# Two-layer transformer trunk with attention, feed-forward, gated linear recurrence and routed experts

A Trainium2 kernel in Tile, and a series of changes to it. Each change is traced through the code, then its result is given.

The kernel keeps 256 tokens in `x` and runs attention, a dense feed-forward, a gated linear recurrence and a mixture of eight experts, with the float32 operands of the large matmuls split into a high and a low F32R part for TensorE. A `Stream` fetches weight pages through five `raws` slots and through loans of idle buffers, and splits them into `whi`/`wlo` pairs that `ws.next` hands out in plan order. The expert part walks `MOE_PHASES` (gate, up and down phases of units 0 to 7), while gathers, rank maps and the final preload run as generators in `moe.tasks` between weight pieces. PSUM is divided into four `B` banks, `y0`, `y1` and two `t` banks. Dependencies between instructions are tracked per tile, and a tile waits for a free slot of its tag at its first write.

## The inputs

The reference program's inputs, by name, type and shape:

~~~text
x: float32 [1, 256, 1024]
c: float32 [1, 1024]
w_ada: float32 [2, 1024, 6144]
b_ada: float32 [2, 6144]
norm_g: float32 [2, 4, 1024]
attn_w_in: float32 [1, 1024, 3080]
fox_b_f: float32 [1, 8]
attn_w_out: float32 [1, 1024, 1024]
ffn_w_gate: float32 [1, 1024, 2816]
ffn_w_up: float32 [1, 1024, 2816]
ffn_w_down: float32 [1, 2816, 1024]
lru_w_in: float32 [1, 1024, 2560]
lru_conv_w: float32 [1, 4, 1280]
lru_conv_b: float32 [1, 1280]
lru_w_a: float32 [1, 10, 128, 128]
lru_b_a: float32 [1, 1280]
lru_w_x: float32 [1, 10, 128, 128]
lru_b_x: float32 [1, 1280]
lru_lambda: float32 [1, 1280]
lru_w_out: float32 [1, 1280, 1024]
moe_w_router: float32 [1, 1024, 8]
moe_b_router: float32 [1, 8]
moe_w_gate: float32 [1, 8, 1024, 3584]
moe_w_up: float32 [1, 8, 1024, 3584]
moe_w_down: float32 [1, 8, 3584, 1024]
~~~

## The kernel

This version passes the check below. Parts that the changes do not touch are left out, as marked.

~~~python
from contextlib import ExitStack
import concourse.bass as bass
import concourse.tile as tile
from concourse.bass import ds
from concourse import mybir
from concourse._compat import with_exitstack
F32 = mybir.dt.float32
F32R = mybir.dt.float32r
BF16 = mybir.dt.bfloat16
U32 = mybir.dt.uint32
I32 = mybir.dt.int32
AF = mybir.ActivationFunctionType
ALU = mybir.AluOpType
AX = mybir.AxisListType
PSUM = bass.MemoryType.PSUM
P = 128
D = 1024
S = 256
KT = 8
EPS = 1e-6
NEG = -1.0e30
N_RNN = 10
N_EXP = 8
N_CH = 7
SUB = 1024
WARM = [14, 4, 2]
NRAW = 5
NHL = 8
NHL0 = 6
LENT = 30
PRE = (7, 6, 1)
LENT0 = 12
ONV = (2, 4, 6)
SM_SPEC = [
# ... lines 35 to 39 left out
SM = {}
# ... lines 41 to 43 left out
    _o += _w
SM_COLS = _o
CAPS = [256, 128, 128, 64, 64, 64, 64]
def phases(chunks):
    out, prev = [], None
    for u, c in chunks:
        out += [(u, c, 0), (u, c, 1)]
        if prev:
            out.append((*prev, 2))
        prev = (u, c)
    return out + [(*prev, 2)]
def moe_phases():
    chunks = [(4 + k // N_CH, k % N_CH) for k in range(4 * N_CH)]
    out = phases([(u, c) for u in (0, 2, 3) for c in range(N_CH)] + chunks)
    for c in range(N_CH):
        k = 3 * c
        spots = [(*chunks[k], 1), (*chunks[k], 2), (*chunks[k + 1], 2)]
        for w in range(3):
            out.insert(out.index(spots[w]) + 1, (1, c, w))
    return out
MOE_PHASES = moe_phases()
def dense_plan():
    def ada(layer, s):
        return [("ada", layer, s, j) for j in range(KT)]
    def mix(main, fill):
        out, nf = [], len(fill) // 2
        nm = len(main) // 2
        done = 0
        for i in range(nm):
            out += main[2 * i:2 * i + 2]
            want = min(nf, -(-(i + 1) * nf * 6 // (nm * 5)))
            while done < want:
                out += fill[2 * done:2 * done + 2]
                done += 1
        return out + fill[2 * done:]
    plan = []
    for i in range(4):
        plan += [("ada", 0, w, 2 * i + j) for w in (1, 0) for j in range(2)]
        plan += [("v", h, i) for h in range(2)]
    att = []
    for h in range(8):
        att += [("q", h), ("k", h)]
    att += [("wo", p) for p in range(8)]
    late = ada(0, 2) + ada(0, 4) + ada(0, 3) + ada(0, 5)
    plan += att[:8] + mix(att[8:16], late[:8]) + mix(att[16:], late[8:])
    ffn = []
    for c in range(6):
# ... lines 91 to 93 left out
        ffn += [("fd", 4 * c + j) for j in range(n)]
    plan += mix(ffn, ada(1, 1) + ada(1, 0) + ada(1, 2) + ada(1, 4) + ada(1, 3))
    lru = []
    for n in range(10):
# ... lines 98 to 100 left out
    lru += [("ax", 2)] + [("lg", n) for n in range(10)] + [("lo", n) for n in range(10)]
    a5 = ada(1, 5)
    plan += lru[:20] + a5[:2] + lru[20:24] + a5[2:4] + lru[24:28]
    plan += a5[4:6] + lru[28:30] + a5[6:] + lru[30:] + [("pad",)]
# ... lines 105 to 107 left out
def trunk_kernel(ctx, tc, xin, cbc, sm_d, at_d, wd, wm, out, stage=9):
    nc = tc.nc
    ctx.enter_context(tc.manual_schedule())
    V, A, T, G, SY = nc.vector, nc.scalar, nc.tensor, nc.gpsimd, nc.sync
    const = ctx.enter_context(tc.tile_pool(name="const", bufs=1))
    raws = ctx.enter_context(tc.tile_pool(name="raws", bufs=NRAW))
    hl = ctx.enter_context(tc.tile_pool(name="hl", bufs=1))
    tmp = ctx.enter_context(tc.tile_pool(name="tmp", bufs=2))
    ps = ctx.enter_context(tc.tile_pool(name="ps", bufs=1, space=PSUM))
    def bank(tag, bufs=1, dt=F32, shape=(P, 512)):
        return ps.tile(list(shape), dt, name=tag, tag=tag, bufs=bufs)
    def wbank():
        return bank("B", 4)
    x = const.tile([P, 2, D], F32, name="x")
    sm = const.tile([P, SM_COLS], F32, name="sm")
    pd = ExitStack()
    poolD = pd.enter_context(tc.tile_pool(name="poolD", bufs=1))
    cond = poolD.tile([P, D], F32, name="cond")
    modc = const.tile([P, 96], F32, name="modc")
    mhalf = const.tile([P, 2], F32, name="mhalf")
    G.memset(mhalf, -0.5)
    def C(name):
        o, w = SM[name]
        return sm[:, o:o + w]
    ident = C("ident")
    class Stream:
        def __init__(s, pages, kinds):
            s.pages, s.kinds = pages, kinds
            s.dma_at = 0
            s.at = 0
            s.raw = {}
            s.ready = []
            s.held = s.live = 0
            s.spare, s.cap, s.act = [], NHL0, True
            s.free, s.used = list(range(NHL)), []
        def load(s):
            while s.dma_at < len(s.pages):
                if s.live < NRAW:
                    make = None
                    tiles = [raws.tile([P, 2 * SUB], F32, name="raw")]
# ... lines 148 to 190 left out
        def pair(s, i, dt=F32, names=("raw", "raw")):
            return [hl.tile([P, SUB], dt, name=n, tag=f"{t}{i}") for n, t in zip(names, ("whi", "wlo"))]
        def lend_pair(s, last, then=None):
            i = s.free.pop()
            s.spare.append((lambda: s.pair(i), last, i, s.free if then is None else then))
        def release(s, n):
            s.held -= n
            s.free += s.used[:n]
            del s.used[:n]
        def fill(s, cap=None, ada=2):
            cap = s.cap if cap is None else cap
            s.load()
# ... lines 203 to 212 left out
        def next(s, want=None):
            while not s.ready:
                s.step()
            hi, lo, kind = s.ready.pop(0)
            assert want is None or kind[0] == want, (kind, want)
            s.held += 1
            return hi, lo, kind
        def done(s, n=1, ada=2):
            s.release(n)
            s.fill(ada=ada)
# ... lines 223 to 229 left out
        def get():
            if r not in regs:
                regs[r] = SY.value_load(regs["perm"][0:1, r:r + 1], min_val=0, max_val=N_EXP - 1)
            return wm[ds(regs[r], 1), i]
# ... lines 234 to 241 left out
    def mods(layer, which):
        o = layer * 48 + which * 8
        return modc[:, o:o + 8], C("ada_b")[:, o:o + 8]
    def norm_g(layer, i):
        o = (layer * 4 + i) * 8
        return C("norm_g")[:, o:o + 8]
    def pre_mod(layer, sc, sh, gi, ab=None, c=slice(0, 8)):
        a, b = ab or [const.tile([P, 8], F32, name=n, bufs=1) for n in ("modA", "modB")]
# ... lines 250 to 257 left out
    def gate_cols(layer, which, gi):
        g = gcol["g"] = tmp.tile([P, 8], F32, name="gcol", bufs=1)
        m, bias = mods(layer, which)
        V.tensor_tensor(g, m, bias, op=ALU.add)
        V.tensor_tensor(g, g, norm_g(layer, gi), op=ALU.mult)
    def gate_steps(pool, tag):
        g = gcol["g"]
        grow = rows["g"] = pool.tile([P, D], F32, name="grow", tag=tag, bufs=1)
        for h in range(2):
            b = wbank()
            for k in range(4):
                T.matmul(b[:, k * P:(k + 1) * P], g[:, h * 4 + k:h * 4 + k + 1].to_broadcast([P, P]),
                         ident, start=True, stop=True)
                yield
            A.activation(grow[:, h * 512:(h + 1) * 512], b, AF.Copy)
    def gate_rows():
        for _ in gate_steps(const, "grow"):
            pass
    def rstd(parts):
        v = tmp.tile([P, 1], F32, name="var", bufs=4)
        V.scalar_tensor_tensor(v, parts[:, 0:1], EPS, parts[:, 1:2], op0=ALU.add, op1=ALU.add)
        r = tmp.tile([P, 1], F32, name="rstd", bufs=4)
        G.tensor_tensor(r, v, mhalf[:, 0:1], op=ALU.pow)
        return r
    def sumsq(src_halves):
        parts = tmp.tile([P, 2], F32, name="parts", bufs=4)
        for h in range(2):
            sq = tmp.tile([P, 512], BF16, name="sq", bufs=1)
            A.activation(sq, src_halves[h], AF.Square, scale=1.0 / 32, accum_out=parts[:, h:h + 1])
        return parts
    def new_xs():
        return const.tile([P, 2, D], F32, name="xs", tag="xs", bufs=1)
# ... lines 290 to 295 left out
    def post_norm(tt, y):
        r = rstd(sumsq(y))
        yg = tmp.tile([P, D], F32, name="yg", bufs=1)
# ... lines 299 to 308 left out
    def split(hi, lo, v32, act=False):
        if act:
            A.activation(hi, v32, AF.Copy)
        else:
            V.tensor_copy(hi, v32)
        V.tensor_tensor(lo, v32, hi.bitcast(F32), op=ALU.subtract)
    def new_hT():
        return [const.tile([P, KT, S], F32R, name=n, tag=n, bufs=1) for n in ("hThi", "hTlo")]
    def make_hT(banks, a, b, pool, hT, ks=range(KT), act=False):
        for k in ks:
            v32 = pool.tile([P, S], F32, name="v32", bufs=2)
            A.activation(v32, banks[k // 2][:, (k % 2) * 256:(k % 2) * 256 + 256], AF.Identity,
                         scale=a[:, k:k + 1], bias=b[:, k:k + 1])
            split(hT[0][:, k], hT[1][:, k], v32, act)
        return hT
# ... lines 324 to 327 left out
    def wstat(o, w, hi, lo):
        wh, wl, _ = w
        for k in range(KT):
            c = slice(k * P, (k + 1) * P)
            mm3(o, wh[:, c], wl[:, c], hi[:, k], lo[:, k], k == 0, k == KT - 1)
    def y_banks():
        return [[bank("y0"), bank("y1")], [bank("t", 2), bank("t", 2)]]
    def down(Y, tt, yh, yl, w, start, stop):
        for h in range(2):
            c = slice(h * 512, (h + 1) * 512)
            mm3(Y[tt][h], yh, yl, w[0][:, c], w[1][:, c], start, stop)
# ... lines 339 to 341 left out
    def finish(Y, last, nxt):
        for tt in range(2):
            for h in range(2):
                c = slice(h * 512, (h + 1) * 512)
                for i, (w, yh, yl, st) in enumerate(last):
                    mm3(Y[tt][h], yh(tt), yl(tt), w[0][:, c], w[1][:, c], st, i == len(last) - 1)
        for tt in range(2):
            post_norm(tt, Y[tt])
        if not nxt:
            return None, None
        rs = []
        xs, banks = new_xs(), [wbank() for _ in range(4)]
        warm(banks[3], last[-1][0][0], WARM[0])
        for tt in range(2):
            rs.append(pre_norm(tt, xs))
            transposes(xs, tt, banks)
        return banks, rs
    def store():
        SY.dma_start(out.rearrange("(t p) d -> p t d", p=P), x)
    pa = ExitStack()
    poolA = pa.enter_context(tc.tile_pool(name="poolA", bufs=1))
    qk, qk32 = {}, {}
    for j in range(2, 8):
        for kind in "qk":
            qk[kind, j] = [poolA.tile([P, S], F32R, name=f"{kind}{n}{j}") for n in ("hi", "lo")]
    vhi = poolA.tile([P, 2, D], F32R, name="vhi")
    vlo = poolA.tile([P, 2, D], F32R, name="vlo")
    id8 = poolA.tile([8, 8], F32R, name="id8")
    c8h = poolA.tile([8, S], F32R, name="c8h")
    c8l = poolA.tile([8, S], F32R, name="c8l")
    pb = ExitStack()
    poolH = pb.enter_context(tc.tile_pool(name="poolH", bufs=1))
    at = poolH.tile([P, 640], F32, name="at")
# ... lines 375 to 415 left out
    wf_hi = poolH.tile([P, 64], F32R, name="wf_hi")
    wf_lo = poolH.tile([P, 64], F32R, name="wf_lo")
    split(wf_hi, wf_lo, C("wf"))
    V.tensor_copy(id8, ident[:8, :8])
    def rope(kind, j):
# ... lines 421 to 423 left out
        t2 = poolH.tile([P, S], F32, name="rt2", bufs=2)
# ... lines 425 to 428 left out
    s8 = const.tile([P, N_RNN], F32, name="s8")
    s4 = const.tile([P, N_RNN], F32, name="s4")
    def forget():
# ... lines 432 to 435 left out
        z, za, ones8 = [poolH.tile([8, S], F32, name=n) for n in ("fz", "fza", "ones8")]
        e1, e2, e3, msk = [poolH.tile([P, N_RNN], F32, name=n) for n in ("e1", "e2", "e3", "msk")]
# ... lines 438 to 469 left out
    qk01 = const.tile([P, 8, S], F32R, name="qk01", tag="xs", bufs=1)
    for n in range(4):
        qk["qk"[n % 2], n // 2] = qk01[:, 2 * n], qk01[:, 2 * n + 1]
    QA = [0, 0, 1, 1, 1, 0, 1, 1, 1, 2, 2, 1, 1, 1, 1, 1]
    QB = [2, 0, 1, 1, 2, 2, 3, 1, 3, 1]
    QC = [0, 2, 1, 1, 1, 2, 0, 2, 0, 1]
    pend, fox = None, forget()
    for i in range(16):
# ... lines 478 to 481 left out
        if j < 4:
            qk32[kind, j] = poolH.tile([P, S], F32, name="qk32", tag="v32", bufs=2)
# ... lines 484 to 494 left out
    poolB = pb.enter_context(tc.tile_pool(name="poolB", bufs=1))
    mask = C("mask")
    pts = []
    pt4 = const.tile([P, 4, 512], F32R, name="pt4", tag="hThi", bufs=1)
    pr4 = const.tile([P, 4, 384], F32, name="pr4", tag="hTlo", bufs=1)
# ... lines 500 to 504 left out
    def scores(p):
        (qh, ql), (kh, kl) = qk["q", p], qk["k", p]
        mx = poolB.tile([P, 4], F32, name="mx", bufs=2)
        res = []
        for hh in range(2):
            r = slice(hh * 64, hh * 64 + 64)
            sb = wbank()
            for tt in range(2):
                t = slice(tt * P, tt * P + P)
                o = sb[:, tt * S:(tt + 1) * S]
                if p >= 4:
                    head = (p - 4) * 2 + hh
                    one = id8[:, head:head + 1].to_broadcast([8, P])
                    T.matmul(o, one, c8h, start=True, stop=False)
                    T.matmul(o, one, c8l, start=False, stop=False)
                mm3(o, qh[r, t], ql[r, t], kh[r], kl[r], p < 4, True)
            pr = pr4[:, 2 * (p % 2) + hh]
            V.tensor_tensor_reduce(pr[:, :P], sb[:, :P], mask[:, P:], 1.0, -3.0e38, op0=ALU.add,
                                   op1=ALU.max, accum_out=mx[:, hh * 2:hh * 2 + 1])
            V.tensor_tensor_reduce(pr[:, P:], sb[:, S:], mask, 1.0, -3.0e38, op0=ALU.add, op1=ALU.max,
                                   accum_out=mx[:, hh * 2 + 1:hh * 2 + 2])
            res.append(pr)
        V.tensor_scalar(mx, mx, -0.125, None, op0=ALU.mult)
        return res, mx
    def exps(res, mx):
        sums = poolB.tile([P, 4], F32, name="sums", bufs=2)
        for hh in range(2):
            for tt in range(2):
                c = slice(0, P) if tt == 0 else slice(P, 384)
                j = hh * 2 + tt
                A.activation(res[hh][:, c], res[hh][:, c], AF.Exp, scale=0.125, bias=mx[:, j:j + 1],
                             accum_out=sums[:, j:j + 1])
        return sums
    def norms(res, sums):
        for hh in range(2):
            for tt in range(2):
                c = slice(0, P) if tt == 0 else slice(P, 384)
                r = sums[:, hh * 2 + tt:hh * 2 + tt + 1]
                A.activation(res[hh][:, c], res[hh][:, c], AF.Copy, scale=r)
    def turn(p, res):
        for hh in range(2):
# ... lines 546 to 549 left out
            T.transpose(b[:, 2 * P:3 * P], pr[:, 2 * P:3 * P], ident)
            ph, pl = pts[hh]
            A.activation(ph[:, :384], b[:, :384], AF.Copy)
            V.tensor_tensor(pl[:, :384], b[:, :384], ph[:, :384].bitcast(F32), op=ALU.subtract)
    def heads_out(p):
        b = wbank()
        c = slice(p * P, p * P + P)
        for hh in range(2):
            ph, pl = pts[hh]
            for kt in range(2):
                t = slice(kt * 256, kt * 256 + 256)
                mm3(b[:, hh * 256:hh * 256 + 256], vhi[:, kt, c], vlo[:, kt, c], ph[:, t], pl[:, t],
                    kt == 0, kt == 1)
        oh = poolB.tile([P, S], F32R, name="oh", bufs=2)
        ol = poolB.tile([P, S], F32R, name="ol", bufs=2)
        for hh in range(2):
            r = slice(hh * 64, hh * 64 + 64)
            src = b[r, hh * 256:hh * 256 + 256]
            A.activation(oh[r], src, AF.Copy)
        for hh in range(2):
            r = slice(hh * 64, hh * 64 + 64)
# ... lines 571 to 573 left out
    Y = y_banks()
    def o_of(t):
        return lambda tt: t[:, (1 - tt) * P:(2 - tt) * P]
    probs, outs = {}, {}
    for p in range(10):
        if p == 3:
            gate_cols(0, 2, 1)
        if p == 5:
            gate_rows()
        if p < 8:
            res, mx = scores(p)
        if 0 <= p - 1 < 8:
            turn(p - 1, probs.pop(p - 1))
        if p < 8:
            sums = exps(res, mx)
            ws.fill(0, QB[p])
            V.reciprocal(sums, sums)
        if 0 <= p - 2 < 7:
            w = ws.next("wo")
# ... lines 593 to 597 left out
        if p < 8:
            norms(res, sums)
            probs[p] = res
        ws.done(int(0 <= p - 2 < 7), ada=QC[p])
    w = ws.next("wo")
    oh, ol = outs.pop(7)
# ... lines 604 to 611 left out
    pa = ExitStack()
    poolH = pa.enter_context(tc.tile_pool(name="poolF", bufs=1))
    hi, lo = make_hT(banks, ma, mb, poolH, new_hT())
    ws.done(1)
    Y = y_banks()
    for c in range(6):
        n = 4 if c < 5 else 2
        bs = [wbank() for _ in range(n)]
        acts = []
        for j in range(n):
            w = ws.next("fg")
            wstat(bs[j][:, :S], w, hi, lo)
            ws.done()
        for j in range(n):
            w = ws.next("fu")
            wstat(bs[j][:, S:], w, hi, lo)
            sg = poolH.tile([P, S], F32, name="sg", bufs=2)
            A.activation(sg, bs[j][:, :S], AF.Silu)
            a32 = poolH.tile([P, S], F32, name="a32", bufs=2)
            V.tensor_tensor(a32, sg, bs[j][:, S:], op=ALU.mult)
            ah = poolH.tile([P, S], F32R, name="ah", bufs=5)
            al = poolH.tile([P, S], F32R, name="al", bufs=5)
            split(ah, al, a32, True)
            acts.append((ah, al))
            ws.done()
        def part(t):
            return lambda tt: t[:, tt * P:(tt + 1) * P]
        if c == 2:
            gate_cols(0, 5, 3)
        if c == 3:
            gate_rows()
        if c < 5:
            for j in range(n):
                w = ws.next("fd")
                for tt in range(2):
                    down(Y, tt, part(acts[j][0])(tt), part(acts[j][1])(tt), w, c == 0 and j == 0, False)
                ws.done()
        else:
            last = []
            for j in range(n):
# ... lines 652 to 658 left out
    pa.close()
    def lend(make, last):
        ws.spare.append((make, len(plan) + 2 * last))
    def spare(tag, w=2 * SUB, pool=None, bufs=1):
        return (pool or poolM).tile([P, w], F32, name="raw", tag=tag, bufs=bufs)
    pa = ExitStack()
    poolR = pa.enter_context(tc.tile_pool(name="poolR", bufs=1))
    conv = poolR.tile([P, N_RNN, S], F32, name="conv")
    rg, aa = [[poolR.tile([P, 5, S], F32, name=f"{t}{g}", tag=f"{t}{g}") for g in range(2)]
              for t in ("rg", "aa")]
    hi, lo = make_hT(banks, ma, mb, poolR, new_hT())
    ws.done(len(last))
    ge = poolR.tile([P, N_RNN, S], F32, name="ge")
    cw, cb_ = C("conv_w"), C("conv_b")
# ... lines 673 to 682 left out
    def conv_split(n):
        ch = poolR.tile([P, S], F32R, name="ch", bufs=2)
        cl = poolR.tile([P, S], F32R, name="cl", bufs=2)
# ... lines 686 to 695 left out
    def gates_act(n, b):
        A.activation(rg[n // 5][:, n % 5], b[:, :S], AF.Sigmoid, bias=C("rb_a")[:, n:n + 1])
        ig = poolR.tile([P, S], F32, name="ig", bufs=2)
        A.activation(ig, b[:, S:], AF.Sigmoid, bias=C("rb_x")[:, n:n + 1])
        V.tensor_tensor(conv[:, n], conv[:, n], ig, op=ALU.mult)
        if n in (3, 7, 9):
            ws.done()
    ys = {}
    def recur(g):
# ... lines 705 to 711 left out
    def gated(a, z):
        g = a // 5
        if a % 5 == 0:
            ys[g] = [poolR.tile([P, 5, S], F32R, name="y", tag=f"{t}{g}") for t in ("rg", "aa")]
        V.tensor_tensor(conv[:, a:z], conv[:, a:z], ge[:, a:z], op=ALU.mult)
        split(*[t[:, a - 5 * g:z - 5 * g] for t in ys[g]], conv[:, a:z], True)
# ... lines 718 to 721 left out
    def gelu(n):
        A.activation(ge[:, n:n + 2], gbk.pop(n).rearrange("p (a b) -> p a b", a=2), AF.Gelu_apprx_tanh)
    beside = {
        2: [lambda: exp_tanh(AF.Exp, aa, s8, 0)],
        3: [lambda: exp_tanh(AF.Exp, aa, s8, 1), lambda: gate_cols(1, 2, 1)],
        4: [lambda: exp_tanh(AF.Tanh, rg, s4, 0)],
        5: [lambda: exp_tanh(AF.Tanh, rg, s4, 1), lambda: recur(0)],
        6: [lambda: gelu(0), lambda: gelu(2), lambda: gated(0, 4)],
        7: [lambda: recur(1), lambda: gelu(4), lambda: gated(4, 5)],
        8: [lambda: gelu(6), lambda: gated(5, 8)],
        9: [lambda: gelu(8)],
    }
    gbk = {}
    for n in range(2 * N_RNN):
        if n in (2, 6, N_RNN):
            axw.append(ws.next("ax"))
        if n < N_RNN:
            w = ws.next("lu")
            b = wbank()
            wstat(b[:, :S], w, hi, lo)
        else:
            m = n - N_RNN
            w = ws.next("lg")
            if m % 2 == 0:
                b = gbk[m] = wbank()
            wstat(b[:, (m % 2) * S:(m % 2 + 1) * S], w, hi, lo)
        if 2 <= n < N_RNN + 2:
            gb = gates_mm(n - 2)
        if 1 <= n <= N_RNN:
            conv_split(n - 1)
        if n < N_RNN:
            conv_step(n, b)
        if 2 <= n < N_RNN + 2:
            gates_act(n - 2, gb)
        if n < N_RNN:
            ws.done()
        else:
            for f in beside.get(m, []):
                f()
            ws.act = m not in ONV
            ws.done(ada=4)
    ws.act = True
    if stage > 3:
        lend(lambda: [spare("hThi", pool=const)], 90)
        lend(lambda: [spare("hTlo", pool=const)], 90)
        ws.cap = 5
        for _ in range(2):
            ws.lend_pair(len(plan) + 2 * LENT)
    gated(8, 10)
    Y = y_banks()
    last = []
    for n in range(N_RNN):
        w = ws.next("lo")
        yh, yl = [t[:, n % 5] for t in ys[n // 5]]
        def part(t):
            return lambda tt: t[:, tt * P:(tt + 1) * P]
        if n < 8:
            for tt in range(2):
                down(Y, tt, part(yh)(tt), part(yl)(tt), w, n == 0, False)
            if n == 4:
                gate_rows()
            ws.done()
        else:
            last.append((w, part(yh), part(yl), False))
# ... lines 786 to 788 left out
    def router(tt, banks):
        t = slice(tt * P, (tt + 1) * P)
        if not tt:
            rsb["h"] = poolR.tile([P, KT, S], F32, name="h32", tag="ge")
# ... lines 793 to 814 left out
    poolM = pa.enter_context(tc.tile_pool(name="poolM", bufs=1))
    xsp = [poolM.tile([P, 2, D], F32R, name=n, tag=n) for n in ("xhi", "xlo")]
    lend(lambda: [spare(t, SUB, bufs=2) for t in ("xTh", "xTl")], 12)
    lend(lambda: [spare("grow", SUB, const), spare("half", SUB)], 100)
    lend(lambda: [spare("xs", 2 * SUB, const)], 20)
    place = []
    ws.lend_pair(len(plan) + 2 * LENT0, place)
    ws.load()
    p1 = poolM.tile([P, 2, 8], F32, name="p1")
    wt = poolM.tile([P, 2, 8], F32, name="wt")
    iota, iota8 = C("iota"), C("iota8")
    lT = poolM.tile([8, S], F32, name="lT", tag="PT", bufs=4)
    A.activation(lT, lb[:8, 256:], AF.Copy)
    for tt in range(2):
        T.matmul(lb[:, tt * 8:tt * 8 + 8], lT[:, tt * P:(tt + 1) * P], ident[:8, :8], start=True, stop=True)
# ... lines 830 to 832 left out
    for tt in range(2):
        A.activation(xsp[0][:, tt], x[:, tt], AF.Copy, scale=rx[tt])
    lg = poolM.tile([P, 2, 8], F32, name="lg")
    m8 = poolM.tile([P, 2, 8], F32, name="m8")
    ix = poolM.tile([P, 2, 8], U32, name="ix")
    ixf = poolM.tile([P, 2, 8], F32, name="ixf")
    g2 = poolM.tile([P, 2, 2], F32, name="g2")
    oh0 = poolM.tile([P, 2, 8], F32, name="oh0")
    sel = poolM.tile([P, 2, 8], BF16, name="sel")
    utri = poolM.tile([P, P], BF16, name="utri")
    one = poolM.tile([P, 1], BF16, name="one")
# ... lines 844 to 868 left out
    def column(t, e):
        return lambda tt: t[:, tt, e:e + 1]
    def gather(items, cols, units, new_bank=lambda: bank("t", 2), taken={}):
        pp = poolM.tile([P, 2, 256], F32R, name="pp", tag="pp", bufs=1)
        o = 0
        offs = []
        for col, n, base in items:
            offs.append(o)
            V.scalar_tensor_tensor(pp[:, :, o:o + n], iota[:, :n].unsqueeze(1).to_broadcast([P, 2, n]),
                                   float(base), col(slice(0, 2)).to_broadcast([P, 2, n]), op0=ALU.add,
                                   op1=ALU.is_equal)
            o += n
        assert o == 256
        res = []
        for i in cols:
            if items[i][1] == 64:
                if len(res) % 2 == 0:
                    xc2 = const.tile([P, 2, KT, P], F32R, name="xTc", tag="hTlo" if res else "hThi", bufs=1)
                xc = xc2[:, len(res) % 2]
                res.append((xc[:, :, 0:64], xc[:, :, 64:128], xc))
            else:
                if i in taken:
                    xh, xl = [t.rearrange("p (k s) -> p k s", k=KT) for t in taken[i]]
                else:
                    xh = poolM.tile([P, KT, P], F32R, name="xTh", bufs=2)
                    xl = poolM.tile([P, KT, P], F32R, name="xTl", bufs=2)
                res.append((xh, xl, None))
        for i in range(3):
            yield
        for k in range(KT):
            if k % 2 == 0:
                b = new_bank()
            c = slice(k * P, (k + 1) * P)
            ob = b[:, (k % 2) * 256:(k % 2) * 256 + 256]
            for tt in range(2):
                T.matmul(ob, xsp[0][:, tt, c], pp[:, tt], start=tt == 0, stop=False)
                T.matmul(ob, xsp[1][:, tt, c], pp[:, tt], start=False, stop=tt == 1)
            if k % 2 == 0:
                continue
            first = offs[cols[0]]
            n = offs[cols[-1]] + items[cols[-1]][1] - first
            v = poolM.tile([P, 2 * S], F32, name="vg", tag="v32", bufs=1)
            v = v.rearrange("p (a q s) -> p a q s", q=2, s=n)[:, (k // 2) % (256 // n)]
            for q in range(2):
                j = k - 1 + q
                A.activation(v[:, q], b[:, q * 256 + first:q * 256 + first + n], AF.Identity,
                             scale=ma[:, j:j + 1], bias=mb[:, j:j + 1])
            kk = slice(k - 1, k + 1)
            for r, i in zip(res, cols):
                o = offs[i] - first
                split(r[0][:, kk], r[1][:, kk], v[:, :, o:o + items[i][1]], True)
            yield
            yield
        for r, u in zip(res, units):
            u.x.append(r)
    def mm2(o, both, rh, rl, start, stop):
        if not stop:
            T.matmul(o, both, rh, start=start, stop=False)
        T.matmul(o[:64], both[:, :64], rl, start=False, stop=False)
        if stop:
            T.matmul(o, both, rh, start=False, stop=True)
    hc2 = []
    def packed_hT():
        if not hc2:
            t = const.tile([P, 2, 4, P], F32R, name="hTc", tag="grow", bufs=1)
            hc2.extend([t[:, 0], t[:, 1]])
        hc2.append(hc2.pop(0))
        return hc2[0]
    class Unit:
        def __init__(s, rank, weight, kind, base=0):
            s.rank, s.weight, s.kind, s.base = rank, weight, kind, base
            s.wide, s.packed = kind == "A", kind == "C"
            s.tiles = 2 if s.wide else 1
            s.pt, s.x, s.sums = [], [], None
        def maps(s):
            for i in range(s.tiles):
                m = poolM.tile([P, 2, S], F32, name="map", tag="v32", bufs=1)[:, :, :P]
                for tt in range(2):
                    o, src = m[:, tt], iota
                    if s.packed:
                        o = o.rearrange("p (a b) -> p a b", a=2)
                        src = iota[:, :64].unsqueeze(1).to_broadcast([P, 2, 64])
                    if s.sums:
                        V.tensor_scalar(o, src, s.rank(tt), s.weight(tt), op0=ALU.is_equal, op1=ALU.mult)
                    else:
                        V.tensor_scalar(o, src, float(s.base + i * P), s.rank(tt), op0=ALU.add,
                                        op1=ALU.is_equal)
                for _ in range(4):
                    yield
                b = bank("t", 2)
                for tt in range(2):
                    T.transpose(b[:, tt * P:(tt + 1) * P], m[:, tt], ident)
                pt = poolM.tile([P, S], F32, name="PT", bufs=4)
                A.activation(pt, b[:, :S], AF.Copy)
                s.pt.append(pt)
                yield
        def proj(s, ws_, banks_, kind, beside):
            for i in range(4):
# ... lines 967 to 977 left out
                beside(i)
                ws_.done()
        def act_gate(s, gb):
            res = []
            for t in range(s.tiles):
                g = poolM.tile([P, 512], F32, name="sg", bufs=2)
                A.activation(g, gb[t], AF.Copy if s.packed else AF.Silu)
                res.append(g)
            return res
        def act_up(s, g, ub):
            if s.packed:
                u = poolM.tile([P, 512], F32, name="sg", bufs=2)
                A.activation(u, ub[0], AF.Copy)
                return [g[0], u]
            for t in range(s.tiles):
                V.tensor_tensor(g[t], g[t], ub[t], op=ALU.mult)
            return g
        def turn(s, a):
            if s.packed:
# ... lines 997 to 1001 left out
                v = poolM.tile([P, 2, S], F32, name="v32", bufs=1)[:, 0]
                A.activation(v, b[:, :256], AF.Silu)
                V.tensor_tensor(v, v, b[:, 256:], op=ALU.mult)
                yield None
                hc = packed_hT()
                v3 = v.rearrange("p (j s) -> p j s", j=4)
                split(hc[:, :, :64], hc[:, :, 64:], v3, True)
                yield [hc]
            res = []
            for t in range(s.tiles):
                b = bank("t", 2)
                for j in range(4):
                    T.transpose(b[:, j * P:(j + 1) * P], a[t][:, j * P:(j + 1) * P], ident)
                hh = poolM.tile([P, 512], F32R, name="hTh", bufs=2)
                hlo = poolM.tile([P, 512], F32R, name="hTl", bufs=2)
                A.activation(hh, b, AF.Copy)
                V.tensor_tensor(hlo, b, hh.bitcast(F32), op=ALU.subtract)
                res.append((hh, hlo))
            yield res
        def down(s, ws_, hT, c, beside, end):
            def piece(yb, w, t, j, first, last):
                for h in range(2):
                    q = slice(h * 512, h * 512 + 512)
                    if s.packed:
                        mm2(yb[h], hT[0][:, j], w[0][:, q], w[1][:, q], first, last)
                    else:
                        hh, hlo = hT[t]
                        sl = slice(j * P, (j + 1) * P)
                        mm3(yb[h], hh[:, sl], hlo[:, sl], w[0][:, q], w[1][:, q], first, last)
            if not s.wide:
                if c == 0:
                    s.yb = [bank("y0"), bank("y1")]
                for j in range(4):
                    w = ws_.next("d")
                    piece(s.yb, w, 0, j, c == 0 and j == 0, c == N_CH - 1 and j == 3)
                    if j == 3:
                        end()
                    beside(j)
                    ws_.done()
                return
            if c == 0:
                s.ya = poolM.tile([P, 2, D], F32, name="ya", tag="xhi")
            yb = [[wbank(), wbank()] for t in range(2)]
            for i in (0, 2):
                ww = [ws_.next("d") for _ in range(2)]
                for t in range(2):
                    for j in (i, i + 1):
                        piece(yb[t], ww[j - i], t, j, j == 0, j == 3)
                        if t and j < 3:
                            beside(j)
                            ws_.done()
                    if i == 0:
                        continue
                    for h in range(2):
                        q = slice(h * 512, h * 512 + 512)
                        if c == 0:
                            V.tensor_copy(s.ya[:, t, q], yb[t][h])
                        else:
                            V.tensor_tensor(s.ya[:, t, q], s.ya[:, t, q], yb[t][h], op=ALU.add)
            end()
            beside(3)
            ws_.done()
    class Moe:
        def __init__(s, stream, first):
            s.ws, s.first, s.late, s.tasks = stream, first, [], []
            s.gate, s.turns, s.hT = {}, [], {}
# ... lines 1068 to 1111 left out
        def down(s, u, c, hT, beside):
            if c == 0 and not u.wide:
                s.drain(s.late)
            def end():
                if c == N_CH - 1:
                    if len(u.pt) < u.tiles:
                        s.drain(s.tasks)
                    s.drain(s.late)
                    s.late.append(s.scatter(u))
                    s.tick()
            u.down(s.ws, hT, c, beside, end)
        def scatter(s, u):
            if u.wide:
                y = [u.ya[:, t] for t in range(2)]
            else:
                y = tmp.tile([P, D], F32, name="ysb", tag="yg", bufs=1)
# ... lines 1128 to 1132 left out
            if s.first:
                total["acc"] = const.tile([P, 2, D], F32, name="acc", tag="xs", bufs=1)
# ... lines 1135 to 1151 left out
        def finish(s, close):
            s.drain(s.tasks)
            for ready in s.late.pop(0):
                if ready:
                    next(close)
            s.drain([close])
# ... lines 1158 to 1164 left out
    cnts = poolM.tile([P, 8], F32, name="cnts")
    srt = poolM.tile([P, 8], F32, name="srt")
    perm = poolM.tile([P, 8], U32, name="perm")
    permf = poolM.tile([P, 8], F32, name="permf")
    permi = poolM.tile([P, 8], I32, name="permi")
    V.tensor_copy(cnts, rb[:, 16:24])
    over = poolM.tile([P, 1], F32, name="over")
    overi = poolM.tile([P, 1], I32, name="overi")
    ohr = poolM.tile([P, 7, 8], F32, name="ohr")
    pr = poolM.tile([P, 2, 7], F32, name="pr")
    wtr = poolM.tile([P, 2, 7], F32, name="wtr")
    jk = poolM.tile([P, 8], F32, name="jk")
    def ranks():
        V.tensor_tensor(g2[:, :, 1:2], m8[:, :, 1:2], m8[:, :, 0:1], op=ALU.subtract)
        A.activation(g2[:, :, 1:2], g2[:, :, 1:2], AF.Exp)
        V.tensor_scalar(g2[:, :, 0:1], g2[:, :, 1:2], 1.0, None, op0=ALU.add)
        V.reciprocal(g2[:, :, 0:1], g2[:, :, 0:1])
        V.tensor_tensor(g2[:, :, 1:2], g2[:, :, 1:2], g2[:, :, 0:1], op=ALU.mult)
        for tt in range(2):
            V.tensor_scalar(wt[:, tt], wt[:, tt], g2[:, tt, 1:2], None, op0=ALU.mult)
            V.scalar_tensor_tensor(wt[:, tt], oh0[:, tt], g2[:, tt, 0:1], wt[:, tt], op0=ALU.mult, op1=ALU.add)
        yield
        V.tensor_copy(srt[:, 7:8], cnts[:, 0:1])
        V.memset(cnts[:, 0:1], -1.0)
        V.max(ixf[:, 0], cnts)
        V.max_index(perm, ixf[:, 0], cnts)
        V.tensor_copy(srt[:, 0:7], ixf[:, 0, 0:7])
        yield
        V.tensor_copy(permf, perm)
        V.tensor_copy(permi, permf)
        regs["perm"] = permi
        yield
        V.tensor_tensor(srt, srt, C("caps"), op=ALU.subtract)
        V.tensor_reduce(over, srt, axis=AX.X, op=ALU.max)
        V.tensor_scalar(over, over, 0.0, None, op0=ALU.max)
        V.tensor_copy(overi, over)
        yield
        V.tensor_tensor(ohr, iota8.unsqueeze(1).to_broadcast([P, 7, 8]),
                        permf[:, 0:7].unsqueeze(2).to_broadcast([P, 7, 8]), op=ALU.is_equal)
        prod = poolM.tile([P, 512], F32, name="sg", bufs=2)[:, :112]
        prod = prod.rearrange("p (t r e) -> p t r e", t=2, r=7)
        for src, dst in ((p1, pr), (wt, wtr)):
            V.tensor_tensor(prod, src.unsqueeze(2).to_broadcast([P, 2, 7, 8]),
                            ohr.unsqueeze(1).to_broadcast([P, 2, 7, 8]), op=ALU.mult)
            V.tensor_reduce(dst, prod, axis=AX.X, op=ALU.add)
            yield
    total = {}
    moe = Moe(ws, True)
    units = [unit0] + [Unit(column(pr, r), column(wtr, r), "ABBCCCC"[r]) for r in range(7)]
    def quad():
        return [(column(pr, r), 64, 0) for r in range(3, 7)]
    def lend_lo():
        lend(lambda: [spare("xlo")], len(pages))
        yield
    def gather_pair():
        yield from gather(pair, [0, 1], units[2:4], taken={1: ws.pair(place[0], F32R, ("xTh", "xTl"))})
    pair = [(column(pr, r), P, 0) for r in (1, 2)]
    both = [(column(pr, 0), P, b) for b in (0, P)]
    plan = {
        (0, 0, 0): [ranks(), unit0.maps()],
        (0, 4, 0): [gather_pair()],
        (2, 2, 0): [units[2].maps()],
        (3, 2, 0): [units[3].maps()],
        (3, 4, 0): [gather(quad(), [0, 1, 2, 3], units[4:8])],
        (3, 5, 2): [gather(both, [0, 1], [units[1]] * 2), lend_lo()],
        (1, 1, 0): [units[1].maps()],
    }
    for r in range(4, 8):
        plan[r, 2, 0] = [units[r].maps()]
    def preload():
        for tt in range(2):
            for h, q in enumerate(cols):
                if tt and h:
                    yield
                b = units[7].sums[tt][h] = wbank()
                T.matmul(b, ident, total["acc"][:, tt, q], start=True, stop=False)
                yield
    cols = [slice(0, 512), slice(512, 1024)]
    units[7].sums = [[None] * 2 for _ in range(2)]
    plan[PRE] = [preload()]
    for ph in MOE_PHASES:
        if ph == (7, 3, 0):
            gate_cols(1, 5, 3)
            moe.tasks.append(gate_steps(const, "hThi"))
            flag = nc.values_load(overi[0:1, 0:1], min_val=0, max_val=S)
        if ph == (4, 0, 0):
            ws.free.append(place.pop())
        moe.tasks += plan.get(ph, [])
        ws.cap = 3 if ph in MOE_PHASES[-4:] else 4 if ph in MOE_PHASES[-7:] else NHL
        moe.phase(units[ph[0]], *ph[1:], ph == MOE_PHASES[-2])
    res = const.tile([P, 2, D], F32, name="res", tag="hTlo")
    def closing(y):
        rs = []
        for tt in range(2):
            parts = sumsq(y[tt])
            for h, q in enumerate(cols):
                V.tensor_tensor(res[:, tt, q], y[tt][h], rows["g"][:, q], op=ALU.mult)
            rs.append(rstd(parts))
            yield
        for tt in range(2):
            for q in cols:
                V.scalar_tensor_tensor(res[:, tt, q], res[:, tt, q], rs[tt], x[:, tt, q], op0=ALU.mult, op1=ALU.add)
                SY.dma_start(out[tt * P:(tt + 1) * P, q], res[:, tt, q])
    acc = total["acc"]
    moe.finish(closing(units[7].sums))
    for tt in range(2):
        for h, q in enumerate(cols):
            A.activation(acc[:, tt, q], units[7].sums[tt][h], AF.Copy)
    with tc.If(flag > 0):
        capv = poolM.tile([P, 8], F32, name="capv")
        ctr = poolM.tile([P, 1], F32, name="ctr")
        tt8 = poolM.tile([P, 8], F32, name="tt8")
        V.tensor_scalar(capv, iota8, 0.0, float(P), op0=ALU.is_equal, op1=ALU.mult)
# ... lines 1278 to 1283 left out
        ro = poolM.tile([P, 2, 2], F32, name="ro")
        zero = poolM.tile([P, 2, 1], F32, name="zero")
        V.memset(zero, 0.0)
        xsp[:] = [poolM.tile([P, 2, D], F32R, name=n, tag=n) for n in ("xhi", "xlo")]
        for tt in range(2):
            r = rstd(sumsq([x[:, tt, :512], x[:, tt, 512:]]))
            for h in range(2):
                q = slice(h * 512, (h + 1) * 512)
                z = poolM.tile([P, 512], F32, name="sg", bufs=2)
                V.tensor_scalar(z, x[:, tt, q], r, None, op0=ALU.mult)
                split(xsp[0][:, tt, q], xsp[1][:, tt, q], z, True)
        with tc.For_i(0, N_EXP) as e:
# ... lines 1296 to 1301 left out
            un = Unit(column(ro, 0), column(ro, 1), "B")
            for _ in gather([(un.rank, P, 0), (column(zero, 0), P, 0)], [0], [un]):
                pass
            for _ in un.maps():
                pass
            pg, kd = [], []
            order = phases([(0, c) for c in range(N_CH)])
            for u, c, w in order:
                for h in range(2):
                    pg.append(lambda c=c, w=w, h=h: wm[ds(e, 1), c * 6 + w * 2 + h])
                    kd += [("gud"[w],)] * 2
            m = Moe(Stream(pg, kd), False)
            for ph in order:
                m.phase(un, *ph[1:])
            m.drain(m.late)
        moe.drain([closing([[acc[:, tt, q] for q in cols] for tt in range(2)])])
    pa.close()
def dense_pieces(i):
    import numpy as np
    ada = i["w_ada"]
    win, wo = i["attn_w_in"][0], i["attn_w_out"][0]
    fg, fu, fd = i["ffn_w_gate"][0], i["ffn_w_up"][0], i["ffn_w_down"][0]
# ... lines 1324 to 1328 left out
    def ks(w, j):
        return w[:, j * P:(j + 1) * P].reshape(KT, P, P).transpose(1, 0, 2).reshape(P, SUB)
    def rows(w, j):
        return w[j * P:(j + 1) * P]
# ... lines 1333 to 1368 left out
def layout(i):
    import numpy as np
    f = np.float32
    def cols(a):
        a = np.asarray(a)
        return a.reshape(-1, P).T
    sm = np.zeros((P, SM_COLS), f)
    def put(name, v):
        o, w = SM[name]
        sm[:v.shape[0], o:o + w] = v
# ... lines 1379 to 1426 left out
_INS = ["x", "c", "sm", "at", "wd", "wm"]
def kernel(**inputs):
# ... lines 1429 to 1434 left out
    for name in _INS:
        a = laid[name]
        arrays[f"in_{name}_dram"] = a
        args.append(nc.dram_tensor(f"in_{name}_dram", a.shape, mybir.dt.from_np(a.dtype),
                                   kind="ExternalInput").ap())
    args.append(nc.dram_tensor("out_0_dram", (S, D), F32, kind="ExternalOutput").ap())
# ... lines 1441 to 1445 left out
~~~

## The check

Each version is built for the chip and then run in the instruction-level simulator with its race detector on. The run must end, and the outputs must be finite and agree with the reference within bounds. A version can fail by a data race (a PSUM bank conflict among them), a semaphore race, a deadlock, NaN or inf, wrong values, a read of memory that it has not written, or a refusal by the build. The simulator fills memory that was never written with NaN and refuses most reads of bytes that still belong to an earlier tile. Tile gives a tile its slot at its first write; tiles of one tag take their slots in the order in which the code first writes them, while other ready work may be reordered; a deadlock over slots is found when the kernel is built.

## Change 1, to the kernel above

~~~diff
--- before.py
+++ after.py
@@ -28,6 +28,8 @@
 NHL = 8
 NHL0 = 6
 LENT = 30
+KL = 8
+GL = 24
 PRE = (7, 6, 1)
 LENT0 = 12
 ONV = (2, 4, 6)
@@ -53,8 +55,8 @@
         prev = (u, c)
     return out + [(*prev, 2)]
 def moe_phases():
-    chunks = [(4 + k // N_CH, k % N_CH) for k in range(4 * N_CH)]
-    out = phases([(u, c) for u in (0, 2, 3) for c in range(N_CH)] + chunks)
+    chunks = [(u, c) for u in (3, 5, 6, 7) for c in range(N_CH)]
+    out = phases([(u, c) for u in (0, 4, 2) for c in range(N_CH)] + chunks)
     for c in range(N_CH):
         k = 3 * c
         spots = [(*chunks[k], 1), (*chunks[k], 2), (*chunks[k + 1], 2)]
@@ -580,6 +582,8 @@
             gate_cols(0, 2, 1)
         if p == 5:
             gate_rows()
+        if p == 7:
+            ws.cap = 3
         if p < 8:
             res, mx = scores(p)
         if 0 <= p - 1 < 8:
@@ -612,7 +616,8 @@
     pa = ExitStack()
     poolH = pa.enter_context(tc.tile_pool(name="poolF", bufs=1))
     hi, lo = make_hT(banks, ma, mb, poolH, new_hT())
-    ws.done(1)
+    ws.cap = NHL0
+    ws.done(1, ada=1)
     Y = y_banks()
     for c in range(6):
         n = 4 if c < 5 else 2
@@ -621,7 +626,7 @@
         for j in range(n):
             w = ws.next("fg")
             wstat(bs[j][:, :S], w, hi, lo)
-            ws.done()
+            ws.done(ada=1 if c < 2 else 2)
         for j in range(n):
             w = ws.next("fu")
             wstat(bs[j][:, S:], w, hi, lo)
@@ -633,7 +638,7 @@
             al = poolH.tile([P, S], F32R, name="al", bufs=5)
             split(ah, al, a32, True)
             acts.append((ah, al))
-            ws.done()
+            ws.done(ada=1 if c < 2 else 2)
         def part(t):
             return lambda tt: t[:, tt * P:(tt + 1) * P]
         if c == 2:
@@ -645,7 +650,7 @@
                 w = ws.next("fd")
                 for tt in range(2):
                     down(Y, tt, part(acts[j][0])(tt), part(acts[j][1])(tt), w, c == 0 and j == 0, False)
-                ws.done()
+                ws.done(ada=1 if c < 2 else 2)
         else:
             last = []
             for j in range(n):
@@ -733,6 +738,7 @@
     }
     gbk = {}
     for n in range(2 * N_RNN):
+        ws.cap = 5 if n < N_RNN else NHL0
         if n in (2, 6, N_RNN):
             axw.append(ws.next("ax"))
         if n < N_RNN:
@@ -762,15 +768,15 @@
             ws.done(ada=4)
     ws.act = True
     if stage > 3:
-        lend(lambda: [spare("hThi", pool=const)], 90)
-        lend(lambda: [spare("hTlo", pool=const)], 90)
-        ws.cap = 5
+        lend(lambda: [spare("hThi", pool=const)], KL)
+        lend(lambda: [spare("hTlo", pool=const)], KL)
         for _ in range(2):
             ws.lend_pair(len(plan) + 2 * LENT)
     gated(8, 10)
     Y = y_banks()
     last = []
     for n in range(N_RNN):
+        ws.cap = 5
         w = ws.next("lo")
         yh, yl = [t[:, n % 5] for t in ys[n // 5]]
         def part(t):
@@ -934,6 +940,11 @@
             hc2.extend([t[:, 0], t[:, 1]])
         hc2.append(hc2.pop(0))
         return hc2[0]
+    wide = []
+    def wide_hT():
+        if not wide:
+            wide.append(poolM.tile([P, 4, 512], F32R, name="hTw", tag="xlo"))
+        return wide[0]
     class Unit:
         def __init__(s, rank, weight, kind, base=0):
             s.rank, s.weight, s.kind, s.base = rank, weight, kind, base
@@ -1012,8 +1023,11 @@
                 b = bank("t", 2)
                 for j in range(4):
                     T.transpose(b[:, j * P:(j + 1) * P], a[t][:, j * P:(j + 1) * P], ident)
-                hh = poolM.tile([P, 512], F32R, name="hTh", bufs=2)
-                hlo = poolM.tile([P, 512], F32R, name="hTl", bufs=2)
+                if s.wide:
+                    hh, hlo = wide_hT()[:, t], wide_hT()[:, 2 + t]
+                else:
+                    hh = poolM.tile([P, 512], F32R, name="hTh", bufs=2)
+                    hlo = poolM.tile([P, 512], F32R, name="hTl", bufs=2)
                 A.activation(hh, b, AF.Copy)
                 V.tensor_tensor(hlo, b, hh.bitcast(F32), op=ALU.subtract)
                 res.append((hh, hlo))
@@ -1222,11 +1236,11 @@
     both = [(column(pr, 0), P, b) for b in (0, P)]
     plan = {
         (0, 0, 0): [ranks(), unit0.maps()],
-        (0, 4, 0): [gather_pair()],
+        (0, 5, 0): [gather(quad(), [0, 1, 2, 3], units[4:8])],
+        (4, 4, 0): [gather_pair()],
         (2, 2, 0): [units[2].maps()],
         (3, 2, 0): [units[3].maps()],
-        (3, 4, 0): [gather(quad(), [0, 1, 2, 3], units[4:8])],
-        (3, 5, 2): [gather(both, [0, 1], [units[1]] * 2), lend_lo()],
+        (2, 5, 2): [gather(both, [0, 1], [units[1]] * 2)],
         (1, 1, 0): [units[1].maps()],
     }
     for r in range(4, 8):
@@ -1247,7 +1261,7 @@
             gate_cols(1, 5, 3)
             moe.tasks.append(gate_steps(const, "hThi"))
             flag = nc.values_load(overi[0:1, 0:1], min_val=0, max_val=S)
-        if ph == (4, 0, 0):
+        if ph == (5, 0, 0):
             ws.free.append(place.pop())
         moe.tasks += plan.get(ph, [])
         ws.cap = 3 if ph in MOE_PHASES[-4:] else 4 if ph in MOE_PHASES[-7:] else NHL
~~~

The change runs unit 4 second and interleaves unit 1 with units 3, 5 and 6, moves the gathers, shortens the `hThi` and `hTlo` loans, retunes `ws.cap` and `ada`, and puts the wide unit's hidden tiles in `xlo`. Two things are to be checked: whether every gather has read `xsp[1]` before `hTw` takes `xlo`, and whether the `grow` loan has ended before `hTc` takes that tag.

`gather` reads `xsp[1]` in its matmuls, and the three gathers are entered at `(0, 5, 0)`, `(4, 4, 0)` and `(2, 5, 2)`. The wide unit's first phase, `(1, 0, 0)`, is inserted behind `(3, 0, 1)`, and its `x` is appended as the last act of the third gather. `lend_lo()` has left `plan`, so no page borrows `xlo`. `hTw`, written after `(1, 0, 1)`, gets its slot.

Unit 4 is of kind `"C"`, so its first `turn` writes `hTc` under `grow`, a tag with one slot. Twenty phases of two pages now precede `(4, 0, 0)`, which puts that turn between pages 44 and 50. The loan of `grow` and `half` keeps its bound of 100 pages, so `grow` holds a page fetched ahead, whose split stands later in the code.

`tc.manual_schedule()` keeps ScalarE's and VectorE's instructions in the written order. `A.activation(hi, v32, AF.Copy)` into `hTc` waits for `grow`, the `lo` subtraction waits for it, and the split that would empty `grow` waits behind both. The build deadlocks.

Verdict: it deadlocks.

Result: the version deadlocked.

~~~text
DeadlockException: Deadlock detected!
Tile t_6673 (needed by I-6674, InstMatmult from kernel.py::1155) is waiting for a slot of tag 't' (without tag= or offset=, a tile's tag is its name) of pool 'ps' (bufs=2); all of that tag's slots are held by t_6649, t_6660.
Tile hTc_6635 (needed by I-6636, InstActivation from kernel.py::313) is waiting for a slot of tag 'grow' of pool 'const' (bufs=1); all of that tag's slots are held by raw_6579.
Tile raw_6642 (needed by I-6643, InstDMACopy from kernel.py::164) is waiting for a slot of tag 'raw' (without tag= or offset=, a tile's tag is its name) of pool 'raws' (bufs=5); all of that tag's slots are held by raw_6500, raw_6518, raw_6539, raw_6557, raw_6603.
If the tiles on a line above must be live at the same time, raise bufs= for their tag or give some of them another tag.
[cut]
~~~

## Change 2, to the kernel above

~~~diff
--- before.py
+++ after.py
@@ -580,6 +580,8 @@
             gate_cols(0, 2, 1)
         if p == 5:
             gate_rows()
+        if p == 7:
+            ws.cap = 3
         if p < 8:
             res, mx = scores(p)
         if 0 <= p - 1 < 8:
@@ -612,7 +614,8 @@
     pa = ExitStack()
     poolH = pa.enter_context(tc.tile_pool(name="poolF", bufs=1))
     hi, lo = make_hT(banks, ma, mb, poolH, new_hT())
-    ws.done(1)
+    ws.cap = NHL0
+    ws.done(1, ada=1)
     Y = y_banks()
     for c in range(6):
         n = 4 if c < 5 else 2
@@ -621,7 +624,7 @@
         for j in range(n):
             w = ws.next("fg")
             wstat(bs[j][:, :S], w, hi, lo)
-            ws.done()
+            ws.done(ada=1 if c < 2 else 2)
         for j in range(n):
             w = ws.next("fu")
             wstat(bs[j][:, S:], w, hi, lo)
@@ -633,7 +636,7 @@
             al = poolH.tile([P, S], F32R, name="al", bufs=5)
             split(ah, al, a32, True)
             acts.append((ah, al))
-            ws.done()
+            ws.done(ada=1 if c < 2 else 2)
         def part(t):
             return lambda tt: t[:, tt * P:(tt + 1) * P]
         if c == 2:
@@ -645,7 +648,7 @@
                 w = ws.next("fd")
                 for tt in range(2):
                     down(Y, tt, part(acts[j][0])(tt), part(acts[j][1])(tt), w, c == 0 and j == 0, False)
-                ws.done()
+                ws.done(ada=1 if c < 2 else 2)
         else:
             last = []
             for j in range(n):
@@ -733,6 +736,7 @@
     }
     gbk = {}
     for n in range(2 * N_RNN):
+        ws.cap = 5 if n < N_RNN else NHL0
         if n in (2, 6, N_RNN):
             axw.append(ws.next("ax"))
         if n < N_RNN:
@@ -771,6 +775,7 @@
     Y = y_banks()
     last = []
     for n in range(N_RNN):
+        ws.cap = 5
         w = ws.next("lo")
         yh, yl = [t[:, n % 5] for t in ys[n // 5]]
         def part(t):
~~~

The change sets `ws.cap` at more points of the attention, feed-forward and recurrent parts, and passes `ada=1` to `ws.done` in the early feed-forward chunks. Two things are to be checked: whether `ws.next` still delivers a pair when the pairs held, those in `axw` included, come near the lowered `ws.cap`, and whether each column of `modc` is written before `pre_mod` or `gate_cols` reads it.

`next` runs `while not s.ready: s.step()` and consults no cap; in the printed lines `s.cap` enters through `fill`, which works ahead. Attention's `q`, `k` and `wo` pieces and the feed-forward pieces pair each `ws.next` with a `ws.done`, the last two `fd` sharing one. In the recurrence `axw` takes a pair at n = 2, 6 and 10, and `gates_act` gives one back at trips 5, 9 and 11, so at most one `ax` and one `lu` or `lg` pair are held: two against a cap of at least 5. The `lo` loop ends with two in `last`. Of eight slots two are lent there and six remain, so a pair is always ready or free.

Pieces come in `dense_plan` order, and `next` steps past `ada` pieces whatever limit a `fill` was given. `late[:8]` is mixed into `q` and `k`, ahead of `gate_cols(0, 2, 1)`. Sets 4 and 3 stand ahead of the third pair of `wo`, and set 5 precedes every `ffn` piece. The mix of 66 `ffn` pieces with 40 of layer 1 reaches `nf` = 20 at pair 27 of 33, so those five sets are written before the last `fd` is handed out. Set 5 of layer 1 lies in the recurrence, ahead of `(7, 3, 0)`.

Verdict: it passes the check.

Result: the version passed the check.

## Change 3, to the kernel above

~~~diff
--- before.py
+++ after.py
@@ -28,7 +28,7 @@
 NHL = 8
 NHL0 = 6
 LENT = 30
-PRE = (7, 6, 1)
+PRE = (7, 5, 2)
 LENT0 = 12
 ONV = (2, 4, 6)
 SM_SPEC = [
@@ -1221,7 +1221,7 @@
     pair = [(column(pr, r), P, 0) for r in (1, 2)]
     both = [(column(pr, 0), P, b) for b in (0, P)]
     plan = {
-        (0, 0, 0): [ranks(), unit0.maps()],
+        (0, 1, 0): [ranks(), unit0.maps()],
         (0, 4, 0): [gather_pair()],
         (2, 2, 0): [units[2].maps()],
         (3, 2, 0): [units[3].maps()],
@@ -1234,8 +1234,6 @@
     def preload():
         for tt in range(2):
             for h, q in enumerate(cols):
-                if tt and h:
-                    yield
                 b = units[7].sums[tt][h] = wbank()
                 T.matmul(b, ident, total["acc"][:, tt, q], start=True, stop=False)
                 yield
@@ -1250,7 +1248,7 @@
         if ph == (4, 0, 0):
             ws.free.append(place.pop())
         moe.tasks += plan.get(ph, [])
-        ws.cap = 3 if ph in MOE_PHASES[-4:] else 4 if ph in MOE_PHASES[-7:] else NHL
+        ws.cap = 4 if ph in MOE_PHASES[-3:-1] else NHL
         moe.phase(units[ph[0]], *ph[1:], ph == MOE_PHASES[-2])
     res = const.tile([P, 2, D], F32, name="res", tag="hTlo")
     def closing(y):
~~~

The change starts `preload` one phase later and drops one of its yields, starts `ranks` and `unit0.maps` two phases later, and lowers `ws.cap` in fewer closing phases. Two things are to be checked: whether the `B` banks that `preload` takes are free of unit 7's remaining work when it writes them, and whether `ranks` has set `regs["perm"]` and `pr` before the stream and `gather_pair` use them.

`MOE_PHASES` ends with `(7, 6, 0)`, `(7, 6, 1)`, `(7, 5, 2)`, `(7, 6, 2)`, so `PRE = (7, 5, 2)` enters `preload` after the last projection. Unit 7's two remaining `down` phases accumulate in `y0` and `y1`, and the bank request printed in `turn` is `bank("t", 2)`. `gate_steps`, with two `B` banks and eight yields, was entered eleven phases earlier, and unit 1's last `down` follows `(6, 5, 2)`. Four steps now write four banks over the four pieces of `(7, 5, 2)`, and `moe.finish` drains `s.tasks` before it runs the scatter. `acc` is complete, since unit 7's first `down` drained `s.late`.

`ranks` sets `regs["perm"]` in its third step and writes `pr` in its fifth, starting at `(0, 1, 0)`, page 4. Unit 0 fills the first 20 phases, so page 40 is the first that needs `perm`. Five `raws`, eight loans and five unlent pairs reach at most 16 pages ahead. `gather_pair` enters nine phases after `ranks`, which is 36 `beside` calls against six yields of the generator that stands first in the list.

Verdict: it passes the check.

Result: the version passed the check.

## Change 4, on top of change 3

~~~diff
--- before.py
+++ after.py
@@ -1265,10 +1265,10 @@
                 SY.dma_start(out[tt * P:(tt + 1) * P, q], res[:, tt, q])
     acc = total["acc"]
     moe.finish(closing(units[7].sums))
-    for tt in range(2):
-        for h, q in enumerate(cols):
-            A.activation(acc[:, tt, q], units[7].sums[tt][h], AF.Copy)
     with tc.If(flag > 0):
+        for tt in range(2):
+            for h, q in enumerate(cols):
+                A.activation(acc[:, tt, q], units[7].sums[tt][h], AF.Copy)
         capv = poolM.tile([P, 8], F32, name="capv")
         ctr = poolM.tile([P, 1], F32, name="ctr")
         tt8 = poolM.tile([P, 8], F32, name="tt8")
~~~

The change moves the copies of `units[7].sums` into `acc` from before `tc.If(flag > 0)` to the start of that block. Two things are to be checked: whether the four `B` banks keep their final sums until the copies have read them and are only then reused in the block, and whether nothing outside the block reads what the copies write to `acc`.

`preload` takes four tiles of `B`, and `wbank()` gives that tag four slots. `closing` reads them in `moe.finish`, and the copies into `acc` are their last readers. Those copies now stand inside `with tc.If(flag > 0):`. Such a block is scheduled as one unit that nothing outside can be interleaved with, so for tiles written outside it and read inside, the reader is the whole block. The four slots come back when the block ends.

Inside the block, `tc.For_i(0, N_EXP)` runs `m.phase(un, *ph[1:])`. The pool `ps` fills eight banks: `B` four times, `y0`, `y1` and `t` twice. `un` keeps `y0` and `y1` for its seven chunks, and `gather`, `maps` and `turn` use `t`, so its projections draw on `B`. The loop waits for a `B` slot, all four are held until the block ends, and the block ends only after the loop. The build deadlocks on this circle.

The second place holds: `acc` is read by the `closing` at the end of the same block, and the first `closing` has already stored `out` from `res`.

Verdict: it deadlocks.

Result: the version deadlocked.

~~~text
DeadlockException: Deadlock detected!
Tile B_14419 (needed by I-14332, BassTileLoopBlock from kernel.py::1293) is waiting for a slot of tag 'B' (without tag= or offset=, a tile's tag is its name) of pool 'ps' (bufs=4); all of that tag's slots are held by B_14161, B_14183, B_14195, B_14205.
If the tiles on a line above must be live at the same time, raise bufs= for their tag or give some of them another tag.
  line 1439, in kernel: with tile.TileContext(nc) as tc:
~~~

## Change 5, on top of change 2

~~~diff
--- before.py
+++ after.py
@@ -28,6 +28,8 @@
 NHL = 8
 NHL0 = 6
 LENT = 30
+KL = 0
+GL = 0
 PRE = (7, 6, 1)
 LENT0 = 12
 ONV = (2, 4, 6)
@@ -44,6 +46,7 @@
     _o += _w
 SM_COLS = _o
 CAPS = [256, 128, 128, 64, 64, 64, 64]
+STEP = 3
 def phases(chunks):
     out, prev = [], None
     for u, c in chunks:
@@ -53,10 +56,10 @@
         prev = (u, c)
     return out + [(*prev, 2)]
 def moe_phases():
-    chunks = [(4 + k // N_CH, k % N_CH) for k in range(4 * N_CH)]
-    out = phases([(u, c) for u in (0, 2, 3) for c in range(N_CH)] + chunks)
+    chunks = [(5 + k // N_CH, k % N_CH) for k in range(3 * N_CH)]
+    out = phases([(u, c) for u in (0, 4, 2, 3) for c in range(N_CH)] + chunks)
     for c in range(N_CH):
-        k = 3 * c
+        k = int(STEP * c)
         spots = [(*chunks[k], 1), (*chunks[k], 2), (*chunks[k + 1], 2)]
         for w in range(3):
             out.insert(out.index(spots[w]) + 1, (1, c, w))
@@ -766,9 +769,8 @@
             ws.done(ada=4)
     ws.act = True
     if stage > 3:
-        lend(lambda: [spare("hThi", pool=const)], 90)
-        lend(lambda: [spare("hTlo", pool=const)], 90)
-        ws.cap = 5
+        lend(lambda: [spare("hThi", pool=const)], KL)
+        lend(lambda: [spare("hTlo", pool=const)], KL)
         for _ in range(2):
             ws.lend_pair(len(plan) + 2 * LENT)
     gated(8, 10)
@@ -820,7 +822,7 @@
     poolM = pa.enter_context(tc.tile_pool(name="poolM", bufs=1))
     xsp = [poolM.tile([P, 2, D], F32R, name=n, tag=n) for n in ("xhi", "xlo")]
     lend(lambda: [spare(t, SUB, bufs=2) for t in ("xTh", "xTl")], 12)
-    lend(lambda: [spare("grow", SUB, const), spare("half", SUB)], 100)
+    lend(lambda: [spare("grow", SUB, const), spare("half", SUB)], GL)
     lend(lambda: [spare("xs", 2 * SUB, const)], 20)
     place = []
     ws.lend_pair(len(plan) + 2 * LENT0, place)
@@ -1227,10 +1229,10 @@
     both = [(column(pr, 0), P, b) for b in (0, P)]
     plan = {
         (0, 0, 0): [ranks(), unit0.maps()],
-        (0, 4, 0): [gather_pair()],
+        (0, 6, 0): [gather(quad(), [0, 1, 2, 3], units[4:8])],
+        (4, 3, 0): [gather_pair()],
         (2, 2, 0): [units[2].maps()],
         (3, 2, 0): [units[3].maps()],
-        (3, 4, 0): [gather(quad(), [0, 1, 2, 3], units[4:8])],
         (3, 5, 2): [gather(both, [0, 1], [units[1]] * 2), lend_lo()],
         (1, 1, 0): [units[1].maps()],
     }
@@ -1252,7 +1254,7 @@
             gate_cols(1, 5, 3)
             moe.tasks.append(gate_steps(const, "hThi"))
             flag = nc.values_load(overi[0:1, 0:1], min_val=0, max_val=S)
-        if ph == (4, 0, 0):
+        if ph == (5, 0, 0):
             ws.free.append(place.pop())
         moe.tasks += plan.get(ph, [])
         ws.cap = 3 if ph in MOE_PHASES[-4:] else 4 if ph in MOE_PHASES[-7:] else NHL
~~~

The change runs unit 4 second, spreads unit 1 over the chunks of units 5 to 7, starts the quad gather at `(0, 6, 0)`, and sets `KL` and `GL` to zero. Two things are to be checked: whether `preload` takes its `B` banks and reads `acc` after unit 1's last `down` and `scatter`, and whether the quad gather has filled `units[4].x` before unit 4's first projection.

`preload` is entered at `PRE = (7, 6, 1)` and takes the four slots of `B` in five steps, while `(7, 6, 1)` and `(7, 5, 2)` offer eight `beside` calls. The tiles are `units[7].sums`, read by `closing` and by copies after the phase loop. With `chunks` starting at unit 5, c = 6 gives k = 18: `chunks[19]` is `(7, 5)`, and `(1, 6, 2)` lands behind `(7, 5, 2)`. Unit 1 is wide, so that `down` asks for `yb = [[wbank(), wbank()] for t in range(2)]`.

No slot is free, so its first `mm3` waits. `tc.manual_schedule()` keeps TensorE's instructions in the written order, so unit 7's last `down` and scatter stand behind it, and `closing` needs that scatter before a bank returns. The build deadlocks. As a second fault, `preload` reads `acc` before unit 1's scatter; the deadlock stops the build before any value exists.

The quad gather needs twelve steps, and `(0, 6, 0)`, `(0, 6, 1)` and `(0, 5, 2)` offer twelve calls before `(4, 0, 0)`, so `units[4].x` is filled.

Verdict: it deadlocks.

Result: the version deadlocked.

~~~text
DeadlockException: Deadlock detected!
Tile B_14099 (needed by I-14103, InstMatmult from kernel.py::328) is waiting for a slot of tag 'B' (without tag= or offset=, a tile's tag is its name) of pool 'ps' (bufs=4); all of that tag's slots are held by B_14021, B_14027, B_14037, B_14057.
If the tiles on a line above must be live at the same time, raise bufs= for their tag or give some of them another tag.
  line 1448, in kernel: with tile.TileContext(nc) as tc:
~~~

## Change 6, to the kernel above

~~~diff
--- before.py
+++ after.py
@@ -934,6 +934,11 @@
             hc2.extend([t[:, 0], t[:, 1]])
         hc2.append(hc2.pop(0))
         return hc2[0]
+    wide = []
+    def wide_hT():
+        if not wide:
+            wide.append(poolM.tile([P, 4, 512], F32R, name="hTw", tag="xlo"))
+        return wide[0]
     class Unit:
         def __init__(s, rank, weight, kind, base=0):
             s.rank, s.weight, s.kind, s.base = rank, weight, kind, base
@@ -1012,8 +1017,11 @@
                 b = bank("t", 2)
                 for j in range(4):
                     T.transpose(b[:, j * P:(j + 1) * P], a[t][:, j * P:(j + 1) * P], ident)
-                hh = poolM.tile([P, 512], F32R, name="hTh", bufs=2)
-                hlo = poolM.tile([P, 512], F32R, name="hTl", bufs=2)
+                if s.wide:
+                    hh, hlo = wide_hT()[:, t], wide_hT()[:, 2 + t]
+                else:
+                    hh = poolM.tile([P, 512], F32R, name="hTh", bufs=2)
+                    hlo = poolM.tile([P, 512], F32R, name="hTl", bufs=2)
                 A.activation(hh, b, AF.Copy)
                 V.tensor_tensor(hlo, b, hh.bitcast(F32), op=ALU.subtract)
                 res.append((hh, hlo))
~~~

The change places the wide unit's transposed hidden tiles in one tile, `hTw`, under the tag `xlo`, in place of the rotating `hTh` and `hTl` tiles. Two things are to be checked: whether the matmuls of one chunk's `down` have read `hTw` before the next chunk's `turn` overwrites it, and whether the tag `xlo` serves both `hTw` and the loan in `lend_lo` without either waiting on the other.

`wide_hT` makes one tile, which every chunk of unit 1 overwrites. In `MOE_PHASES`, `(1, c, 2)` follows `chunks[3c + 1]` and `(1, c + 1, 1)` follows `chunks[3c + 3]`, so each `down` stands before the next `turn`. The access history of the tile makes the new write wait for those reads, and the first place holds.

The tag `xlo` has one slot. `lend_lo` stands right behind `gather(both, ...)`, entered at `(3, 5, 2)`, and its bound of at least `2 * len(pages)` pieces lies past the whole stream. From then on `xlo` is refilled with pages fetched ahead. Four phases lie between `(1, 0, 0)`, which needs that gather, and `(1, 0, 1)`, after which the first `turn` writes `hTw`.

At that write `xlo` holds a page whose split stands later in the code. `A.activation(hh, b, AF.Copy)` waits for the slot, and `V.tensor_tensor(hlo, ...)` waits for `hh`. `tc.manual_schedule()` keeps both engines' instructions in the written order, so the split waits behind them. The two `t` banks stay with the two transposed tiles, the next `bank("t", 2)` waits too, and the build deadlocks.

Verdict: it deadlocks.

Result: the version deadlocked.

~~~text
DeadlockException: Deadlock detected!
Tile t_9261 (needed by I-9262, InstMatmult from kernel.py::965) is waiting for a slot of tag 't' (without tag= or offset=, a tile's tag is its name) of pool 'ps' (bufs=2); all of that tag's slots are held by t_9233, t_9241.
Tile hTw_9238 (needed by I-9239, InstActivation from kernel.py::1025) is waiting for a slot of tag 'xlo' of pool 'poolM' (bufs=1); all of that tag's slots are held by raw_9161.
Tile raw_9252 (needed by I-9253, InstDMACopy from kernel.py::162) is waiting for a slot of tag 'raw' (without tag= or offset=, a tile's tag is its name) of pool 'raws' (bufs=5); all of that tag's slots are held by raw_9069, raw_9089, raw_9119, raw_9197, raw_9219.
If the tiles on a line above must be live at the same time, raise bufs= for their tag or give some of them another tag.
[cut]
~~~
